# A change to a kernel

A Trainium2 kernel in raw Bass. Each change is traced through the code before it is run; then its result is given, and at the end why.

## The inputs

From the reference program:

~~~python
D_MODEL = 1024
BATCH = 1
SEQ = 256
DEPTH = 1
MEM_LEN = 256
EPS = 1e-5
NEG = -1e30
RET_HEADS = 4
RET_DK = 64
RET_DV = 128
RET_CHUNK = 128
MOBA_HEADS = 8
MOBA_HD = 64
MOBA_BLOCK = 256
MOBA_TOPK = 3
MOBA_QCHUNK = 32
MEM_HEADS = 4
MEM_HD = 128
N_BRANCH = 3
N_EXPERTS = 32
TOP_K = 4
D_FF = D_MODEL
SWIGLU_LIMIT = 7.0
SWIGLU_ALPHA = 1.702
MOE_BLOCK = 256
RET_Q = RET_HEADS * RET_DK
RET_V = RET_HEADS * RET_DV
MOBA_W = MOBA_HEADS * MOBA_HD
MEM_W = MEM_HEADS * MEM_HD
IN_SPLITS = (RET_Q, RET_Q, RET_V, RET_V, MOBA_W, MOBA_W, MOBA_W, MEM_W, N_BRANCH * D_MODEL)
D_IN = sum(IN_SPLITS)
SPLIT_POINTS = tuple(int(v) for v in np.cumsum(IN_SPLITS)[:-1])
kernel_name = "hybrid_retention_moba_memory_moe"
_drawn_inputs = setup_inputs
def setup_inputs(seed: int = 0) -> dict:
    key = jax.random.key(seed)
    ks = jax.random.split(key, 24)
    f32 = jnp.float32
    def nrm(k, shape, fan_in):
        return jax.random.normal(k, shape, f32) * (fan_in ** -0.5)
    def gain(k, shape):
        return 1.0 + 0.02 * jax.random.normal(k, shape, f32)
    L = DEPTH
    return {
        "x": jax.random.normal(ks[0], (BATCH, SEQ, D_MODEL), f32),
        "mem": jax.random.normal(ks[1], (BATCH, MEM_LEN, D_MODEL), f32),
        "g_mix": gain(ks[2], (L, D_MODEL)),
        "w_in": nrm(ks[3], (L, D_MODEL, D_IN), D_MODEL),
        "b_gate": 0.01 * jax.random.normal(ks[4], (L, N_BRANCH * D_MODEL), f32),
        "g_ret_out": gain(ks[5], (L, RET_DV)),
        "g_moba_q": gain(ks[6], (L, MOBA_HD)),
        "g_moba_k": gain(ks[7], (L, MOBA_HD)),
        "g_mem": gain(ks[8], (L, D_MODEL)),
        "w_mem_kv": nrm(ks[9], (L, D_MODEL, 2 * MEM_W), D_MODEL),
        "g_mem_q": gain(ks[10], (L, MEM_HD)),
        "g_mem_k": gain(ks[11], (L, MEM_HD)),
        "w_br_ret": nrm(ks[12], (L, RET_V, D_MODEL), RET_V),
        "w_br_moba": nrm(ks[13], (L, MOBA_W, D_MODEL), MOBA_W),
        "w_br_mem": nrm(ks[14], (L, MEM_W, D_MODEL), MEM_W),
        "w_out": nrm(ks[15], (L, D_MODEL, D_MODEL), D_MODEL),
        "g_ffn": gain(ks[16], (L, D_MODEL)),
        "w_router": nrm(ks[17], (L, D_MODEL, N_EXPERTS), D_MODEL),
        "b_router": 0.01 * jax.random.normal(ks[18], (L, N_EXPERTS), f32),
        "w_mlp1": nrm(ks[19], (L, N_EXPERTS, D_MODEL, 2 * D_FF), D_MODEL),
        "b_mlp1": 0.01 * jax.random.normal(ks[20], (L, N_EXPERTS, 2 * D_FF), f32),
        "w_mlp2": nrm(ks[21], (L, N_EXPERTS, D_FF, D_MODEL), D_FF),
        "b_mlp2": 0.01 * jax.random.normal(ks[22], (L, N_EXPERTS, D_MODEL), f32),
    }
def setup_inputs(seed=0):
    import zlib
    import numpy as np
    out = dict(_drawn_inputs(seed))
    spreads = {}
    factors = {'b_gate': 3.87,
     'g_moba_q': 11.473,
     'g_moba_k': 2.851,
     'g_mem': 4.56,
     'g_mem_q': 2.995,
     'g_mem_k': 2.812,
     'b_mlp1': 21.599,
     'b_mlp2': 24.789,
     'g_ret_out': 5.028,
     'b_router': 3.814,
     'g_ffn': 2.829}
    for name, (base, spread) in spreads.items():
        noise = np.random.default_rng([zlib.crc32(name.encode()), seed]).standard_normal(out[name].shape)
        drawn = base * np.exp(spread * noise) if base else spread * noise
        out[name] = __import__('jax').numpy.asarray(drawn.astype(out[name].dtype))
    for name, factor in factors.items():
        out[name] = (out[name] * factor).astype(out[name].dtype)
    return out
~~~

## The kernel

This version passes the check below. Parts that the changes do not touch are left out, as marked.

~~~python
import concourse.bass as bass
from concourse import mybir
from contextlib import ExitStack
F32 = mybir.dt.float32
F32R = mybir.dt.float32r
BF16 = mybir.dt.bfloat16
I32 = mybir.dt.int32
U32 = mybir.dt.uint32
ALU = mybir.AluOpType
ACT = mybir.ActivationFunctionType
AX = mybir.AxisListType
P = 128
S = 256
TT = S // P
D = 1024
KC = D // P
EPS = 1e-5
RET_H, RET_DK, RET_DV = 4, 64, 128
MOBA_H, MOBA_HD = 8, 64
MEM_H, MEM_HD = 4, 128
NE = 32
# ... lines 22 to 24 left out
SL = 64
# ... lines 26 to 33 left out
GI = {name: i for i, (name, _) in enumerate(GROUPS)}
# ... lines 35 to 88 left out
SCORE_COLS = [slice(0, P), slice(P, 384)]
RQK_BANKS = (0, 1, 4, 5)
HEADS = [("moba", h) for h in range(MOBA_H)] + [("mem", h) for h in range(MEM_H)]
# ... lines 92 to 96 left out
def schedule():
# ... lines 98 to 116 left out
    for s, g in enumerate(SLOTS):
# ... lines 118 to 122 left out
        done = [out_block(a) for a in (2 * s - 4, 2 * s - 3) if 0 <= a < MOBA_H]
# ... lines 124 to 145 left out
    steps += [("split", rest.pop(0)), ("split", rest.pop(0)), ("half", "out0")]
    steps += [("group", "out1")] + tasks(*[("xT", t, 0) for t in tiles])
    steps += [("half", "out1")] + tasks(*[("xT", t, 1) for t in tiles]) + [("route",)]
    assert not rest and sorted(s[1] for s in steps if s[0] == "split") == SPLIT_UNITS
    return steps
LATE = [("cnt",), ("off",), ("tabT",), ("tab",)]
B2_ITEM = 6
UP_BANK = 6
END = IU
SCATTER_BEHIND = range(1, 7)
LATE_END = 5
# ... lines 157 to 164 stand in the diff
RI = {n: i + 1 for i, n in enumerate(ROUTE)}
STEPS = schedule()
TASKS = {s[1:]: n for n, s in enumerate([s for s in STEPS if s[0] == "task"])}
N_TASKS = len(TASKS)
def host_constants():
# ... lines 170 to 174 left out
    for h in range(RET_H):
        lg = np.log1p(-np.exp2(-5.0 - h))
        d = np.where(diff >= 0, np.exp(np.maximum(diff, 0) * lg), 0.0) * RET_DK ** -0.5
# ... lines 178 to 180 left out
    for tt in range(TT):
# ... lines 182 to 197 left out
def build(nc, a, out):
    ctx = ExitStack()
    with ctx:
        def sem(name):
            return ctx.enter_context(nc.semaphore(name))
# ... lines 203 to 206 left out
        V = {"cv": sb("V_cv", [P, TT, 512], scope=low)}
# ... lines 208 to 227 left out
        mT = hT
# ... lines 229 to 276 left out
        SG = sb("SG", [P, TT, SL])
# ... lines 278 to 285 left out
        lg = sb("lg", [P, TT, NE])
# ... lines 287 to 293 left out
        X = sb("X", [P, TT, D])
# ... lines 295 to 299 left out
        ident, before, ones, slotn = (misc[:, i * P:(i + 1) * P] for i in range(4))
# ... lines 301 to 304 left out
        fold = misc[:, 4 * P + 64:4 * P + 96]
        fourfold = misc[0:NE, 4 * P + 96:4 * P + 96 + P]
        brt = sb("brt", [P, NE])
        gains = sb("gains", [P, 4 * KC + 5])
        gcol = gains[:, 0:2 * KC]
        fcol = gains[:, 2 * KC:3 * KC]
        qgain = gains[:, 3 * KC:3 * KC + 5]
        rowgain = gains[:, 3 * KC + 5:].rearrange("p (h c o) -> p h c o", h=2, o=1)
        stat = sb("stat", [P, 3, 16 * len(NORMS)])
# ... lines 314 to 317 left out
        v8 = sb("v8", [P, TT, 8])
        i8 = sb("i8", [P, TT, 8], U32)
        i8f = sb("i8f", [P, TT, 8])
        nv = sb("nv", [P, TT])
        mg0, posm0 = sb("mg0", [P, TT], BF16), sb("posm0", [P, TT])
# ... lines 323 to 325 left out
        parts_lg = ohw[:, :, :, :].rearrange("p t k e -> p (t k e)")
# ... lines 327 to 331 left out
        before16, ones16 = (shared[:, 256:512].bitcast(BF16)[:, i * P:(i + 1) * P] for i in range(2))
        wr = shared[:, 0:256].rearrange("p (k e) -> p k e", e=NE)
# ... lines 334 to 344 left out
        xT = hx[:, :, :].rearrange("p t (k s) -> p (t k) s", s=S)
# ... lines 346 to 353 left out
        PS = ctx.enter_context(nc.psum_tensor("PS", [P, 4096], F32))
        banks = [PS[:, i * 512:(i + 1) * 512] for i in range(8)]
# ... lines 356 to 364 left out
        first_ga, pos0_done, pos_done = sem("first_ga"), sem("pos0_done"), sem("pos_done")
# ... lines 366 to 372 left out
        mem_in, const_in, table_in, bcast_in, b1_in, b2_in = (sem(n) for n in ("mem_in", "const_in", "table_in", "bcast_in", "b1_in", "b2_in"))
        unit_used = sem("unit_used")
        task_done = sem("task_done")
        pair_free = [sem(f"pair_free{i}") for i in range(2)]
        bank_read = [sem(f"bank_read{i}") for i in range(4)]
        sq_done, sd_done = sem("sq_done"), sem("sd_done")
        rs_done = sem("rs_done")
        ss_done = sem("ss_done")
# ... lines 381 to 383 left out
        sig_done = sem("sig_done")
        y_done = sem("y_done")
        x2_done = sem("x2_done")
# ... lines 387 to 392 stand in the diff
        wh_done, wl_done = sem("wh_done"), sem("wl_done")
        hTh_done, hTl_done = sem("hTh_done"), sem("hTl_done")
        part_high = sem("part_high")
        bias_in, bsel_in = sem("bias_in"), sem("bsel_in")
        rout = sem("rout")
        rexp = sem("rexp")
        b1h, b1l, b1_cut = sem("b1h"), sem("b1l"), sem("b1_cut")
        zeroed = sem("zeroed")
        up_used, down_used = sem("up_used"), sem("down_used")
        sg_done = sem("sg_done")
# ... lines 403 to 414 left out
        N_CONST, N_BCAST = 1, 2
# ... lines 416 to 419 left out
        def mix_high_part(m):
            return mix_hi[HI_SLOT[SPLIT_UNITS.index(m)]]
        def in_sbuf(eng, key):
            n = TASKS[key]
            eng.wait_ge(bank_read[n % 4], n // 4 + 1)
# ... lines 425 to 430 stand in the diff
            return bank_read[TASKS[key] % 4]
        def pair_sem(g):
            return pair_free[GI[g] % 2]
# ... lines 434 to 464 left out
        def _(sp):
# ... lines 466 to 498 left out
            for m, (g, hk) in enumerate(UNITS):
# ... lines 500 to 555 left out
                if m == 3:
                    sp.dma_start(misc[:, :], a["misc"]).then_inc(const_in, 16)
                    for t in range(TT):
                        sp.dma_start(X[:, t, :], a["x"][0, t * P:(t + 1) * P, :]).then_inc(x_half[t], 16)
# ... lines 560 to 565 left out
            sp.wait_ge(task_done, TASKS[("yT", 1, TT - 1)] + 1)
# ... lines 567 to 574 left out
            first_row(5, 0)
            load_w1_row(FIRST_IN[6], 1, ring[6][:, FF2:2 * FF2], ring_in[6])
            sp.wait_ge(unit_used, N_MIX)
# ... lines 578 to 584 stand in the diff
                if kind == "up":
                    sp.wait_ge(up_used, W1U * j + u + 1)
                else:
                    sp.wait_ge(down_used, W2U * j + u + 1)
            for n, load in enumerate(LOADS[:-IU]):
# ... lines 590 to 652 left out
        def _(pool):
            def normalised(h):
# ... lines 655 to 658 left out
                for it in range(TT):
                    cols = SCORE_COLS[it] if HEADS[h][0] == "moba" else slice(it * S, (it + 1) * S)
                    ins = pool.tensor_scalar(probs[h % 4][:, cols], probs[h % 4][:, cols], smx[:, 3, 2 * h + it:2 * h + it + 1], None, ALU.mult)
                ins.then_inc(norm_done, 1)
# ... lines 663 to 665 left out
            pool.tensor_copy(before16, before).then_inc(zeroed, 1)
            pool.tensor_copy(ones16, ones).then_inc(zeroed, 1)
            pool.wait_ge(zeroed, 2)
            for q in range(4):
                for half in range(2):
                    pool.memset(half_rows[32 * q:32 * q + 32, half * SL:(half + 1) * SL], float(q % 2 == half)).then_inc(zeroed, 1)
        @block.scalar
        def _(act):
            def roots(name, count, n):
                i = NORMS.index(name)
                act.wait_ge(sq_done, sum(SQUARES[:i + 1]))
                if SUMS[i]:
# ... lines 678 to 683 stand in the diff
                act.wait_ge(ss_done, sum(SUMS[:i + 1]))
                act.wait_ge(eps2_done, 1 + (name == "ck"))
                for t in range(TT):
                    cols = slice(16 * i + t * heads, 16 * i + (t + 1) * heads)
                    ins = act.activation(stat[:, 1, cols], stat[:, 0, cols], ACT.Sqrt, bias=eps2[:, e + t:e + t + 1], scale=1.0 / n)
                ins.then_inc(sd_done, 1)
            def row_squares(name, src):
                i = NORMS.index(name)
                for t in range(TT):
                    if sum(SQUARES[:i]) + t:
                        act.wait_ge(sq_done, sum(SQUARES[:i]) + t)
                    act.activation(sq, src[:, t, :], ACT.Square,
                                   accum_out=stat[:, 0, 16 * i + t:16 * i + t + 1]).then_inc(sq_done, 1)
# ... lines 697 to 711 left out
            for step in STEPS:
# ... lines 713 to 733 left out
                elif step[0] == "exp":
# ... lines 735 to 740 left out
                    for it in range(TT):
                        cols = SCORE_COLS[it] if HEADS[h][0] == "moba" else slice(it * S, (it + 1) * S)
                        act.activation(pr[:, cols], (pr if HEADS[h][0] == "moba" else b)[:, cols], ACT.Exp,
                                       bias=smx[:, 1, 2 * h + it:2 * h + it + 1],
                                       accum_out=smx[:, 2, 2 * h + it:2 * h + it + 1]).then_inc(exp_done, 1)
                elif step[0] == "group":
                    g = step[1]
                    P2 = pair[GI[g] % 2]
# ... lines 749 to 763 left out
                    elif g in V:
# ... lines 765 to 774 left out
                        for t in range(TT):
                            scale = rx_sq[:, t:t + 1] if g == "rv" else stat[:, 2, 16 * norm + t:16 * norm + t + 1]
                            ins = act.activation(V[g][:, t, :], P2[:, t, :], ACT.Copy, scale=scale)
# ... lines 778 to 781 left out
                else:
# ... lines 783 to 790 left out
                    elif kind == "pT":
                        h = key[1]
                        n = 384 if HEADS[h][0] == "moba" else 512
                        act.wait_ge(task_done, TASKS[key] + 1)
                        if h >= 4:
                            act.wait_ge(task_done, TASKS[("pv",) + out_block(h - 4)] + 1)
                        act.activation(PT[h % 4][:, 0:n], b[:, 0:n], ACT.Copy).then_inc(read_sem(key), 1)
                    elif kind == "pv":
                        br, c = key[1:]
                        act.wait_ge(task_done, TASKS[key] + 1)
                        act.activation(oTp[br][0][:, c, :], b[:, 0:S], ACT.Copy).then_inc(part_high, 1)
                    elif kind == "oT":
                        br, t = key[1:]
                        act.wait_ge(task_done, TASKS[key] + 1)
                        act.activation(oTp[br][0][:, :, t * P:(t + 1) * P], b.rearrange("p (c s) -> p c s", s=P), ACT.Copy,
                                       scale=qgain[:, 4:5]).then_inc(part_high, 1)
                    elif kind == "yT":
                        n, t = key[1:]
                        act.wait_ge(task_done, TASKS[key] + 1)
                        act.activation(hTh[:, 4 * n:4 * n + 4, t * P:(t + 1) * P], b.rearrange("p (c s) -> p c s", s=P),
                                       ACT.Copy).then_inc(part_high, 1)
                    elif kind == "xT":
# ... lines 813 to 825 stand in the diff
                    act.wait_ge(b1_in, 64)
                    act.wait_ge(b1l, 1)
                    act.activation(b1s[:, :], b1raw[:, :], ACT.Copy).then_inc(b1h, 1)
# ... lines 829 to 838 stand in the diff
            def first_gathered_rows():
                for c, b, gathered, copied in ((0, banks[3], first_ga, first_rows), (2, banks[6], ga_pe, rows_act)):
                    act.wait_ge(gathered, 1)
                    act.activation(R[:, :].rearrange("p (x c) -> p x c", c=4)[:, :, c:c + 2],
                                   b[:, 0:256].rearrange("p (x c) -> p x c", c=2), ACT.Copy).then_inc(copied, 1)
            def slot_weights():
                act.wait_ge(rout, RI["nv"])
                for t in range(TT):
                    act.activation(e4[:, t, :], v8[:, t, 0:4], ACT.Exp, bias=nv[:, t:t + 1],
                                   accum_out=se[:, t:t + 1]).then_inc(rexp, 1)
                load_table(ACT.Sigmoid, 3)
            def output_rows(i):
                act.wait_ge(down_used, W2U * (i + 1))
                act.activation(Y[:, :], banks[2], ACT.Copy).then_inc(yc, 1)
            def scatter_matrix(i):
                act.wait_ge(st_pe, i + 1)
                act.activation(ST[:, :], banks[6][:, 0:S], ACT.Copy).then_inc(st_act, 1)
# ... lines 856 to 900 left out
        def _(dve):
            def linked(ins, s, value):
                ins.then_inc(s, 1)
                dve.wait_ge(s, value)
            def reciprocal_roots(name, count):
                i = NORMS.index(name)
                dve.wait_ge(sd_done, i + 1)
                linked(dve.reciprocal(stat[:, 2, 16 * i:16 * i + count], stat[:, 1, 16 * i:16 * i + count]), rs_done, i + 1)
                return stat[:, 2, 16 * i:16 * i + count]
            def row_roots(name):
                i, e = NORMS.index(name), TT * (name == "mem")
                reciprocal_roots(name, TT)
                sd = stat[:, 1, 16 * i:16 * i + TT]
                dve.scalar_tensor_tensor(eps2[:, e:e + TT], sd, EPS, sd, ALU.mult, ALU.mult).then_inc(eps2_done, 1)
            def with_gain(src, k0, k1, c):
                dve.tensor_tensor(hTf[:, k0:k1, :], src[:, k0:k1, :],
# ... lines 917 to 922 stand in the diff
                                      ALU.is_equal, ALU.mult).then_inc(sg_done, 1)
            def bias_rows(i):
                dve.tensor_scalar(BL[:, :], half_rows[:, :], bsel[:, bass.ds(i, 1)], None, ALU.mult).then_inc(sg_done, 1)
            def mix_low(m):
                k = SPLIT_UNITS.index(m)
# ... lines 928 to 933 left out
            for i, (k0, k1) in enumerate(PIECES):
# ... lines 935 to 938 left out
            for step in STEPS:
# ... lines 940 to 953 left out
                if step[0] == "sums":
                    h = step[1]
                    cols = slice(2 * h, 2 * h + 2)
# ... lines 957 to 965 left out
                if step[0] in ("group", "half", "evac"):
# ... lines 967 to 969 left out
                    P2 = pair[GI[g] % 2]
                    free = pair_sem(g)
                    rx = stat[:, 2, 0:TT]
                    if g == "rqk":
# ... lines 974 to 977 left out
                        for c in (0, 2):
                            b = RQK_BANKS[c]
                            ins = dve.tensor_copy(qTs[g][:, c:c + 2, :],
# ... lines 981 to 1003 left out
                    elif g.startswith("gate"):
# ... lines 1005 to 1007 left out
                        for t in range(TT):
                            ins = dve.scalar_tensor_tensor(gate_homes[i][:, t, :], P2[:, t, :], rx[:, t:t + 1], gate_bias[:, 512 * i:512 * i + 512],
                                                           ALU.mult, ALU.add)
                            if t:
                                ins.then_inc(free, 1)
                    elif g.startswith("br_"):
                        n, br = int(g[-1]), g[3:-1]
                        gate = 2 * {"ret": 0, "moba": 1, "mem": 2}[br] + n
                        half = slice(512 * n, 512 * n + 512)
                        dve.wait_ge(unit_used, UNITS_DONE[GI[g]])
                        dve.wait_ge(sig_done, gate + 2)
                        if br == BRANCH_ORDER[0][1]:
                            dve.tensor_tensor(y[:, :, half], P2, gate_homes[gate][:, :, :], ALU.mult).then_inc(free, 1)
                        else:
                            gated = gate_homes[gate][:, :, :]
                            linked(dve.tensor_tensor(gated, P2, gated, ALU.mult), free, GI[g] // 2 + 1)
                            k = 2 * n + (br == BRANCH_ORDER[-1][1]) + 1
                            if k % 2:
                                first = f"br_{BRANCH_ORDER[0][1]}{n}"
                                dve.wait_ge(pair_sem(first), GI[first] // 2 + 1)
                            linked(dve.tensor_tensor(y[:, :, half], y[:, :, half], gated, ALU.add), y_done, k)
                    elif g.startswith("out"):
# ... lines 1030 to 1041 stand in the diff
                done = read_sem(key)
                blocks = b.rearrange("p (c s) -> p c s", s=P)
                if kind == "qT":
                    g, t = key[1:]
                    dst = qTs[g][:, :, t * P:(t + 1) * P]
                    dve.wait_ge(task_done, TASKS[key] + 1)
                    c = ("mq", "mk", "cq", "ck").index(g)
                    scale = {"mq": MOBA_HD ** -0.5, "cq": MEM_HD ** -0.5}.get(g, 1.0)
                    dve.tensor_scalar(dst, blocks, qgain[:, c:c + 1], scale, ALU.mult, ALU.mult).then_inc(done, 1)
                elif kind == "ret_s":
                    h = key[1]
                    dve.wait_ge(task_done, TASKS[key] + 1)
# ... lines 1054 to 1056 left out
                    if h >= 2:
                        dve.wait_ge(task_done, TASKS[("ret_o", h // 2 - 1)] + 1)
                    dve.tensor_tensor(retS[h % 2], b[:, 0:384], decay[:, 384 * h:384 * h + 384], ALU.mult).then_inc(done, 1)
# ... lines 1060 to 1070 left out
                elif kind == "sc":
                    h = key[1]
                    hh, moba = HEADS[h][1], HEADS[h][0] == "moba"
                    cols = slice(2 * h, 2 * h + 2)
# ... lines 1075 to 1087 left out
                    else:
                        linked(dve.tensor_reduce(smx[:, 0, cols], b.rearrange("p (t s) -> p t s", s=S), AX.X, ALU.max),
                               max_done, 2 * h + 1)
                        dve.tensor_scalar(smx[:, 1, cols], smx[:, 0, cols], -1.0, None, ALU.mult).then_inc(max_done, 1)
                elif kind == "pv":
                    br, c = key[1:]
                    dve.wait_ge(part_high, PARTS.index(key) + 1)
                    dve.tensor_tensor(oTp[br][1][:, c, :], b[:, 0:S], oTp[br][0][:, c, :].bitcast(F32), ALU.subtract).then_inc(done, 1)
                elif kind in ("oT", "yT"):
                    t = key[2]
                    dve.wait_ge(part_high, PARTS.index(key) + 1)
# ... lines 1099 to 1103 left out
                    if key[1] == "ret":
                        dve.wait_ge(pair_sem("gate5"), GI["gate5"] // 2 + 1)
                        dve.scalar_tensor_tensor(low_part, blocks, qgain[:, 4:5], high_part.bitcast(F32), ALU.mult, ALU.subtract)\
                            .then_inc(done, 1)
                    else:
# ... lines 1109 to 1150 stand in the diff
                                      i8f[:, t, 0:4].rearrange("p (k o) -> p k o", o=1).to_broadcast([P, 4, NE]),
                                      ALU.is_equal).then_inc(rout, 1)
                dve.tensor_scalar(nv[:, :], v8[:, :, 0], -1.0, None, ALU.mult).then_inc(rout, 1)
                first_gathered(0, banks[4], first_xt, first_xg)
                dve.wait_ge(rout, RI["oh1"])
                for t in range(TT):
                    dve.tensor_reduce(MG[:, t, :], oh[:, t, :, :].rearrange("p k e -> p e k"), AX.X, ALU.add).then_inc(rout, 1)
                first_gathered(2, banks[5], xt_pe, xg)
                dve.wait_ge(rexp, TT)
                linked(dve.reciprocal(se[:, TT:2 * TT], se[:, 0:TT]), rout, RI["rse"])
                linked(dve.tensor_tensor(e4[:, :, :], e4[:, :, :],
                                         se[:, TT:2 * TT].rearrange("p (t o) -> p t o", o=1).to_broadcast([P, TT, 4]), ALU.mult),
                       rout, RI["w4"])
                for t in range(TT):
                    dve.tensor_tensor(ohw[:, t, :, :], oh[:, t, :, :],
                                      e4[:, t, :].rearrange("p (k o) -> p k o", o=1).to_broadcast([P, 4, NE]),
                                      ALU.mult).then_inc(rout, 1)
                dve.wait_ge(rout, RI["ow1"])
                for t in range(TT):
                    dve.tensor_reduce(G[:, t, :], ohw[:, t, :, :].rearrange("p k e -> p e k"), AX.X, ALU.add).then_inc(rout, 1)
# ... lines 1171 to 1187 left out
            def add(i, q):
                t, n = q // 2, q % 2
                dve.wait_ge(sc_pe, 4 * i + (q + 1))
                half = slice(512 * n, 512 * n + 512)
# ... lines 1192 to 1195 left out
            def late_task(key):
                kind, b, done = key[0], late_bank(key), late_read[LATE.index(key) % 2]
# ... lines 1198 to 1261 left out
            dve.wait_ge(rout, RI["bsel"])
# ... lines 1263 to 1266 left out
            for q in range(4):
                add(j - 2, q)
# ... lines 1269 to 1273 left out
            dve.tensor_copy(Y2[0:SL, :], banks[0][0:SL, :]).then_inc(last_rows, 1)
            for t in range(TT):
                dve.wait_ge(sc_pe, 4 * (j - 1) + 2 * t + 2)
                dve.tensor_tensor(acc[:, t, 512:D], acc[:, t, 512:D], banks[LAST_BANK[t, 1]], ALU.add).then_inc(end_dve, 1)
        @block.tensor
        def _(pe):
# ... lines 1280 to 1289 stand in the diff
            unit = 0
            for step in STEPS:
                if step[0] in ("split", "exp", "sums", "silu", "gates", "evac", "route"):
                    continue
                if step[0] in ("group", "half", "rest"):
# ... lines 1295 to 1300 left out
                    if g == "rqk":
                        for k in range(KC):
                            w = raw[k // 4][:, :].rearrange("p (k n) -> p k n", k=4)[:, k % 4, :]
                            if k in PIECE_AT:
                                pe.wait_ge(hTf_done, PIECE_AT.index(k) + 1)
# ... lines 1306 to 1347 left out
                    for t, hk in order:
                        m = unit + hk
                        if t == 0:
                            pe.wait_ge(wl_done, SPLIT_UNITS.index(m) + 1)
                        for kk in range(4):
                            k = 4 * hk + kk
                            rows = slice(t * P, (t + 1) * P)
                            wh = mix_high_part(m)[:, :].rearrange("p (k n) -> p k n", k=4)[:, kk, :]
                            wl = rest[m % MIX_RING][:, :].rearrange("p (k n) -> p k n", k=4)[:, kk, :]
                            pe.matmul(pair[gi_ % 2][:, t, :], parts[0][:, k, rows], wh, start=(k == 0), stop=False)
                            pe.matmul(pair[gi_ % 2][:, t, :], parts[0][:, k, rows], wl, start=False, stop=False)
                            mm = pe.matmul(pair[gi_ % 2][:, t, :], parts[1][:, k, rows], wh, start=False, stop=(k == kc - 1))
                        if t == 1:
# ... lines 1361 to 1366 stand in the diff
                key = step[1:]
                kind, b, n = key[0], bank(key), TASKS[key]
                if n >= 4:
                    pe.wait_ge(bank_read[n % 4], n // 4)
                def transposes(src, blocks=4):
                    for c in range(blocks):
                        mm = pe.transpose(b[:, c * P:(c + 1) * P], src(c), ident)
                    return mm
# ... lines 1375 to 1432 left out
                elif kind == "pv":
# ... lines 1434 to 1440 left out
                    for jt in range(TT):
                        q0 = P * jt if br == "moba" else 0
                        for i, a in enumerate(heads):
# ... lines 1444 to 1451 left out
                    nn, t = key[1:]
                    pe.wait_ge(y_done, 2 * nn + 2)
                    mm = transposes(lambda c: y[:, t, nn * 512 + c * P:nn * 512 + (c + 1) * P])
# ... lines 1455 to 1489 stand in the diff
                pe.matmul(banks[2][:, NE:2 * NE], ones, MG[:, 0, :], start=True, stop=False)
                pe.matmul(banks[2][:, NE:2 * NE], before, MG[:, 1, :], start=False, stop=True).then_inc(pos_done, 1)
            def late_task(key):
                kind, b, n = key[0], late_bank(key), LATE.index(key)
# ... lines 1494 to 1498 left out
                elif kind == "tabT":
                    pe.wait_ge(rout, RI["g1"])
                    for t in range(TT):
                        pe.transpose(b[0:NE, t * P:(t + 1) * P], posm[:, t, :], ident)
                        mm = pe.transpose(b[0:NE, S + t * P:S + (t + 1) * P], G[:, t, :], ident)
                elif kind == "off":
                    pe.wait_ge(rout, RI["n"])
# ... lines 1506 to 1613 left out
            def body(j):
# ... lines 1615 to 1648 left out
                    scatter_transposes(j - 1)
                token_transposes(j + 1)
                act_transposes(j, banks[5])
# ... lines 1652 to 1659 stand in the diff
            n_items = number_of_items(pe)
            with pe.Fori(LOOPED, n_items - 1) as j:
                body(j)
            j = n_items - 1
            pe.wait_ge(xg, j + 1)
            for u in range(W1U):
# ... lines 1666 to 1669 left out
                if u in (1, 2):
                    t = u - 1
                    pe.matmul(banks[LAST_BANK[t, 0]], ident, acc[:, t, 0:512], start=True, stop=False)
# ... lines 1673 to 1682 left out
            def last_pair(item):
                for n in range(2):
                    half = (n + item) % 2
# ... lines 1686 to 1714 left out
def kernel(x, mem, g_mix, w_in, b_gate, g_ret_out, g_moba_q, g_moba_k, g_mem, w_mem_kv, g_mem_q, g_mem_k, w_br_ret, w_br_moba,
# ... lines 1716 to 1722 left out
    cols = [arrays[n][0].reshape(KC, P).T for n in ("g_mix", "g_mem", "g_ffn")]
    rows = arrays["g_ffn"][0].reshape(2, P, 4).transpose(1, 0, 2).reshape(P, KC)
    cols += [np.tile(arrays[n][0], P // arrays[n].shape[1])[:, None] for n in ("g_moba_q", "g_moba_k", "g_mem_q", "g_mem_k", "g_ret_out")]
# ... lines 1726 to 1739 left out
~~~

## The check

Each version is built for the chip and then run in the instruction-level simulator with its race detector on. The run must end, and the outputs must be finite and agree with the reference within bounds. A version can fail by a data race, a semaphore race, a deadlock, NaN or inf, wrong values, a read of memory that it has not written, or a refusal by the build. The simulator fills memory that was never written with NaN and refuses most reads of bytes that still belong to an earlier tile.

## Change 1, to the kernel above

~~~diff
--- before.py
+++ after.py
@@ -157,8 +157,8 @@
 LATE_AT = {3: LATE[0:1], 4: LATE[1:3], LATE_END: LATE[3:]}
 NORMS = ["x", "mq", "mk", "mem", "cq", "ck", "ret0", "ret1", "x2"]
 SQUARES = [2, 1, 1, 2, 1, 1, 1, 1, 4]
-SUMS = [0, 1, 1, 0, 1, 1, 1, 1, 1]
-ROUTE = ["lg0", "lg1", "max0", "max1", "mg0", "mi0", "mi1", "pm0", "if", "oh0", "oh1", "nv", "m0", "m1", "rse", "w4", "ow0", "ow1",
+SUMS = [0, 1, 1, 0, 1, 1, 1, 1, 0]
+ROUTE = ["lg0", "max0", "mga", "lg1", "max1", "mgb", "pma", "pmb", "mi0", "mi1", "if", "oh0", "oh1", "nv", "m0", "m1", "rse", "w4", "ow0", "ow1",
          "g0", "g1", "pm", "g3", "n", "off", "offr", "s1", "s2", "s3", "t1", "t2", "u1", "u2", "u3", "si", "sz",
          "posi", "gi", "bsel", "it"]
 PARTS = [s[1:] for s in schedule() if s[0] == "task" and s[1] in ("pv", "oT", "yT")]
@@ -387,6 +387,8 @@
         silu_done = sem("silu_done")
         lg_parts, lg_copied = sem("lg_parts"), sem("lg_copied")
         row0_done, logits_done = sem("row0_done"), sem("logits_done")
+        wr_scaled, first_turned = sem("wr_scaled"), sem("first_turned")
+        x2_bias, x2_sd, x2_rs = sem("x2_bias"), sem("x2_sd"), sem("x2_rs")
         late_done = sem("late_done")
         late_read = [sem(f"late_read{i}") for i in range(2)]
         warm = sem("warm")
@@ -425,6 +427,8 @@
         def late_in_sbuf(eng, key):
             n = LATE.index(key)
             eng.wait_ge(late_read[n % 2], n // 2 + 1)
+        turned_last = [banks[7][:, 0:2 * P], banks[0][:, 0:2 * P]]
+        logit_parts, logits_in, places_in = (banks[2], banks[4]), (banks[3], banks[5]), (banks[3], banks[7])
         def late_bank(key):
             return banks[6 + LATE.index(key) % 2]
         def read_sem(key):
@@ -578,7 +582,7 @@
             load_apart(APART[0], 0, 0)
             first_row(5, 1)
             load_w1_row(FIRST_IN[6], 0, ring[6][:, 0:FF2], first_half[FIRST_IN[6]])
-            sp.wait_ge(lg_parts, 1)
+            sp.wait_ge(lg_parts, TT)
             load_apart_row(APART[0], 1, hview[:, 0:FF2])
             def used(load):
                 kind, j, u = load
@@ -678,6 +682,12 @@
                     act.wait_ge(ss_done, sum(SUMS[:i + 1]))
                 act.activation(stat[:, 1, 16 * i:16 * i + count], stat[:, 0, 16 * i:16 * i + count], ACT.Sqrt,
                                bias=eps, scale=1.0 / n).then_inc(sd_done, 1)
+            def x2_root(t):
+                i = 16 * NORMS.index("x2") + t
+                act.wait_ge(sq_done, sum(SQUARES[:-1]) + TT + t + 1)
+                act.wait_ge(x2_bias, 1)
+                act.activation(stat[:, 1, i:i + 1], stat[:, 1, 8 + TT + t:9 + TT + t], ACT.Sqrt,
+                               bias=stat[:, 2, 8 + t:9 + t], scale=1.0 / D).then_inc(x2_sd, 1)
             def head_roots(name, heads, n):
                 i, e = NORMS.index(name), TT * (name == "ck")
                 act.wait_ge(sq_done, sum(SQUARES[:i + 1]))
@@ -813,13 +823,10 @@
                         t, kk = key[1:]
                         act.wait_ge(task_done, TASKS[key] + 1)
                         if t == 0:
-                            for c in range(4):
-                                ins = act.activation(mT[:, 4 * kk + c, t * P:(t + 1) * P], b[:, c * P:(c + 1) * P], ACT.Copy,
-                                                     scale=fcol[:, 4 * kk + c:4 * kk + c + 1])
-                            ins.then_inc(read_sem(key), 1)
+                            act.activation(mT[:, 4 * kk:4 * kk + 4, 0:P], b.rearrange("p (c s) -> p c s", s=P),
+                                           ACT.Copy).then_inc(read_sem(key), 1)
                         if (t, kk) == (1, 1):
-                            act.wait_ge(ss_done, sum(SUMS))
-                            roots("x2", TT, D)
+                            x2_root(1)
                             load_table(ACT.Exp, 2)
                 if step == ("group", "br_moba0"):
                     act.wait_ge(task_done, TASKS[("pv",) + out_block(NH - 1)] + 1)
@@ -829,10 +836,12 @@
                 if step == ("group", "br_mem1"):
                     load_table(ACT.Sqrt, 1)
                 for n, t in {("half", "out0"): [(0, 0), (0, 1)], ("half", "out1"): [(1, 0)], ("task", "xT", 0, 1): [(1, 1)]}.get(step, []):
-                    act.wait_ge(x2_done, TT * n + t + 1)
+                    act.wait_ge(x2_done, TT * n + t + 1 + (n * t))
                     act.wait_ge(sq_done, sum(SQUARES[:-1]) + TT * n + t)
                     act.activation(squares[:, :], X[:, t, 512 * n:512 * n + 512], ACT.Square,
                                    accum_out=stat[:, 1, 8 + TT * n + t:9 + TT * n + t]).then_inc(sq_done, 1)
+                    if (n, t) == (1, 0):
+                        x2_root(0)
             def gathered_rows(i):
                 act.wait_ge(ga_pe, i + 1)
                 act.activation(R[:, :], banks[3], ACT.Copy).then_inc(rows_act, 1)
@@ -917,6 +926,10 @@
                                   gcol[:, c + k0:c + k1].rearrange("p (c o) -> p c o", o=1).to_broadcast([P, k1 - k0, S]),
                                   ALU.mult).then_inc(hTf_done, 1)
             rx2 = stat[:, 2, 16 * NORMS.index("x2"):16 * NORMS.index("x2") + TT]
+            def x2_reciprocal(t):
+                i = 16 * NORMS.index("x2") + t
+                dve.wait_ge(x2_sd, t + 1)
+                dve.reciprocal(rx2[:, t:t + 1], stat[:, 1, i:i + 1]).then_inc(x2_rs, 1)
             def gather_matrix(i):
                 for t in range(TT):
                     dve.tensor_scalar(SG[:, t, :], slotn[:, 0:SL], posi[:, t, bass.ds(i, 1)], rx2[:, t:t + 1],
@@ -1030,12 +1043,24 @@
                         n = int(g[-1])
                         half = slice(512 * n, 512 * n + 512)
                         rows = {("half", "out0"): [0, 1], ("half", "out1"): [0, 1]}.get(step, [])
+                        if step == ("half", "out1"):
+                            dve.wait_ge(sq_done, sum(SQUARES[:-1]) + TT)
+                            dve.tensor_scalar(stat[:, 2, 8:8 + TT], stat[:, 1, 8:8 + TT], 1.0 / D, EPS, ALU.mult, ALU.add).then_inc(x2_bias, 1)
+                            dve.wait_ge(zeroed, 10)
+                            dve.wait_ge(bsel_in, 16)
+                            bias_rows(0)
                         for t in rows:
                             if n == 1 and t == 0:
                                 dve.wait_ge(row0_done, 1)
                             else:
                                 dve.wait_ge(unit_used, UNITS_DONE[GI[g]])
-                            dve.tensor_tensor(X[:, t, half], X[:, t, half], P2[:, t, :], ALU.add).then_inc(x2_done, 1)
+                            if (n, t) == (1, 1):
+                                x2_reciprocal(0)
+                                for c in range(2):
+                                    cols = slice(512 + 256 * c, 768 + 256 * c)
+                                    dve.tensor_tensor(X[:, t, cols], X[:, t, cols], P2[:, t, 256 * c:256 * c + 256], ALU.add).then_inc(x2_done, 1)
+                            else:
+                                dve.tensor_tensor(X[:, t, half], X[:, t, half], P2[:, t, :], ALU.add).then_inc(x2_done, 1)
                     continue
                 key = step[1:]
                 kind, b = key[0], bank(key)
@@ -1109,42 +1134,40 @@
                         dve.tensor_tensor(low_part, blocks, high_part.bitcast(F32), ALU.subtract).then_inc(done, 1)
                 elif kind == "xT":
                     t, kk = key[1:]
-                    if t == 1:
+                    if (t, kk) == (1, 0):
                         dve.wait_ge(task_done, TASKS[key] + 1)
-                        dve.tensor_tensor(mT[:, 4 * kk:4 * kk + 4, P:S], blocks,
-                                          fcol[:, 4 * kk:4 * kk + 4].rearrange("p (c o) -> p c o", o=1).to_broadcast([P, 4, P]),
-                                          ALU.mult).then_inc(done, 1)
-                    if (t, kk) == (1, 0):
+                        dve.tensor_copy(mT[:, 0:4, P:S], blocks).then_inc(done, 1)
                         dve.wait_ge(bcast_in, 16 * N_BCAST)
+                        dve.tensor_tensor(wr, wr, fcol.rearrange("p (k o) -> p k o", o=1).to_broadcast([P, KC, NE]), ALU.mult)\
+                            .then_inc(wr_scaled, 1)
                     if (t, kk) == (1, 1):
-                        dve.wait_ge(sq_done, sum(SQUARES))
-                        i = NORMS.index("x2")
-                        dve.tensor_tensor(stat[:, 0, 16 * i:16 * i + TT], stat[:, 1, 8:8 + TT], stat[:, 1, 10:10 + TT], ALU.add)\
-                            .then_inc(ss_done, 1)
-                        dve.wait_ge(lg_parts, 1)
-                        dve.tensor_copy(parts_lg, banks[2][:, 0:S]).then_inc(lg_copied, 1)
-                        reciprocal_roots("x2", TT)
+                        dve.wait_ge(first_turned, 1)
+                        dve.tensor_copy(mT[:, 4:6, P:S], turned_last[0].rearrange("p (c s) -> p c s", s=P))
+                        dve.wait_ge(task_done, TASKS[key] + 1)
+                        dve.tensor_copy(mT[:, 6:8, P:S], turned_last[1].rearrange("p (c s) -> p c s", s=P)).then_inc(done, 1)
+                        for tt in range(TT):
+                            dve.wait_ge(lg_parts, tt + 1)
+                            dve.tensor_copy(parts_lg[:, tt * P:(tt + 1) * P], logit_parts[tt][:, 0:P]).then_inc(lg_copied, 1)
+                        x2_reciprocal(1)
             def route():
                 r = stat[:, 2, 16 * NORMS.index("x2"):]
-                dve.wait_ge(zeroed, 10)
-                dve.wait_ge(bsel_in, 16)
-                bias_rows(0)
-                dve.wait_ge(logits_done, 1)
-                for t in range(TT):
-                    dve.scalar_tensor_tensor(lg[:, t, :], banks[3][:, t * NE:(t + 1) * NE], r[:, t:t + 1], brt[:, :],
-                                             ALU.mult, ALU.add).then_inc(rout, 1)
-                dve.wait_ge(rout, RI["lg1"])
-                for t in range(TT):
-                    dve.max(v8[:, t, :], lg[:, t, :]).then_inc(rout, 1)
-                dve.wait_ge(rout, RI["max1"])
-                dve.tensor_tensor(mg0[:, :], lg[:, :, 0], v8[:, :, 3], ALU.is_ge).then_inc(rout, 1)
+                for t, (logit, largest) in enumerate((("lg0", "max0"), ("lg1", "max1"))):
+                    dve.wait_ge(logits_done, t + 1)
+                    dve.wait_ge(x2_rs, t + 1)
+                    linked(dve.scalar_tensor_tensor(lg[:, t, :], logits_in[t][:, 0:NE], r[:, t:t + 1], brt[:, :], ALU.mult, ALU.add),
+                           rout, RI[logit])
+                    linked(dve.max(v8[:, t, :], lg[:, t, :]), rout, RI[largest])
+                    dve.tensor_tensor(mg0[:, t:t + 1], lg[:, t, 0:1], v8[:, t, 3:4], ALU.is_ge).then_inc(rout, 1)
+                for t, (chosen, place) in enumerate((("mga", "pma"), ("mgb", "pmb"))):
+                    dve.wait_ge(rout, RI[chosen])
+                    dve.wait_ge(pos0_done, t + 1)
+                    linked(dve.scalar_tensor_tensor(posm0[:, t:t + 1], places_in[t][:, P:P + 1], 1.0, mg0[:, t:t + 1], ALU.add, ALU.mult),
+                           rout, RI[place])
+                    dve.tensor_scalar(SG[:, t, :], slotn[:, 0:SL], posm0[:, t:t + 1], rx2[:, t:t + 1],
+                                      ALU.is_equal, ALU.mult).then_inc(sg_done, 1)
                 for t in range(TT):
                     dve.max_index(i8[:, t, :], v8[:, t, :], lg[:, t, :]).then_inc(rout, 1)
-                dve.wait_ge(pos0_done, 1)
-                linked(dve.scalar_tensor_tensor(posm0[:, :], banks[3][:, P:P + TT], 1.0, mg0[:, :], ALU.add, ALU.mult), rout, RI["pm0"])
-                for t in range(TT):
-                    dve.tensor_scalar(SG[:, t, :], slotn[:, 0:SL], posm0[:, t:t + 1], rx2[:, t:t + 1],
-                                      ALU.is_equal, ALU.mult).then_inc(sg_done, 1)
+                dve.wait_ge(rout, RI["mi1"])
                 linked(dve.tensor_copy(i8f[:, :, :], i8[:, :, :]), rout, RI["if"])
                 for t in range(TT):
                     dve.tensor_tensor(oh[:, t, :, :], iota32.rearrange("p (o e) -> p o e", o=1).to_broadcast([P, 4, NE]),
@@ -1280,10 +1303,16 @@
             def keep_warm(count, b):
                 for _ in range(count):
                     pe.transpose(b[:, 0:P], ident, ident)
-            def biases(i):
+            def biases(i, halves=(0, 1)):
                 pe.wait_ge(sg_done, 3 * (i + 1) if not isinstance(i, int) or i else 1)
-                for n in range(2):
+                for n in halves:
                     pe.matmul(up_sums(i)[:, n * 512:(n + 1) * 512], BL[:, :], b1s[:, n * 512:(n + 1) * 512], start=True, stop=False)
+            def logits(t, kk):
+                for g in range(4):
+                    mm = pe.matmul(logit_parts[t][g * NE:(g + 1) * NE, 0:P], wr[:, 4 * kk + g, :], mT[:, 4 * kk + g, t * P:(t + 1) * P],
+                                   start=(kk == 0), stop=(kk == 1))
+                if kk == 1:
+                    mm.then_inc(lg_parts, 1)
             pe.wait_ge(warm, 2)
             for n in [P] * 9 + [SL]:
                 pe.matmul(banks[7][:, 0:n], warm_tile, warm_tile[:, 0:n], start=True, stop=True)
@@ -1361,6 +1390,10 @@
                             mm.then_inc(unit_used, 1)
                         elif g == "out1" and hk == units[-1]:
                             mm.then_inc(row0_done, 1)
+                            pe.wait_ge(wr_scaled, 1)
+                            for tt in range(TT):
+                                in_sbuf(pe, ("xT", tt, 0))
+                            logits(1, 0)
                     if step[0] == "half":
                         unit += kc // 4
                     continue
@@ -1455,35 +1488,34 @@
                 elif kind == "xT":
                     t, kk = key[1:]
                     pe.wait_ge(x2_done, TT * kk + t + 1)
-                    mm = transposes(lambda c: X[:, t, (4 * kk + c) * P:(4 * kk + c + 1) * P])
+                    if (t, kk) == (1, 1):
+                        for half in range(2):
+                            for c in range(2):
+                                k = 4 + 2 * half + c
+                                mm = pe.transpose(turned_last[half][:, c * P:(c + 1) * P], X[:, t, k * P:(k + 1) * P], ident)
+                            if half == 0:
+                                mm.then_inc(first_turned, 1)
+                                pe.wait_ge(x2_done, 5)
+                    else:
+                        mm = transposes(lambda c: X[:, t, (4 * kk + c) * P:(4 * kk + c + 1) * P])
                 mm.then_inc(task_done, 1)
-                if key[0] == "xT" and key[2] == 1:
-                    kk = key[1]
-                    if kk == 1:
-                        keep_warm(7, banks[0])
-                    for t in range(TT):
-                        in_sbuf(pe, ("xT", t, kk))
-                    if kk == 0:
-                        pe.wait_ge(bcast_in, 16 * N_BCAST)
-                        pe.wait_ge(x2_done, TT)
-                    for g in range(4):
-                        mm = pe.matmul(banks[2][g * NE:(g + 1) * NE, 0:S], wr[:, 4 * kk + g, :], mT[:, 4 * kk + g, :],
-                                       start=(kk == 0), stop=(kk == 1))
-                    if kk == 1:
-                        mm.then_inc(lg_parts, 1)
-                        keep_warm(4, banks[0])
-                        pe.wait_ge(lg_copied, 1)
-                        for t in range(TT):
-                            mm = pe.matmul(banks[3][:, t * NE:(t + 1) * NE], parts_lg[:, t * P:(t + 1) * P], fold,
-                                           start=True, stop=True)
-                        mm.then_inc(logits_done, 1)
-                        pe.wait_ge(b1h, 1)
-                        biases(0)
-                        keep_warm(2, banks[2])
-            def first_positions():
-                pe.wait_ge(rout, RI["mg0"])
-                pe.matmul(banks[3][:, P:P + TT], before16, mg0[:, :], start=True, stop=False)
-                pe.matmul(banks[3][:, P + 1:P + TT], ones16, mg0[:, 0:1], start=False, stop=True).then_inc(pos0_done, 1)
+            def first_routing():
+                in_sbuf(pe, ("xT", 0, 1))
+                logits(0, 0)
+                logits(0, 1)
+                in_sbuf(pe, ("xT", 1, 1))
+                logits(1, 1)
+                for t in range(TT):
+                    pe.wait_ge(lg_copied, t + 1)
+                    pe.matmul(logits_in[t][:, 0:NE], parts_lg[:, t * P:(t + 1) * P], fold, start=True, stop=True).then_inc(logits_done, 1)
+                pe.wait_ge(b1h, 1)
+                biases(0, (0,))
+                pe.wait_ge(rout, RI["mga"])
+                pe.matmul(places_in[0][:, P:P + 1], before16, mg0[:, 0:1], start=True, stop=True).then_inc(pos0_done, 1)
+                pe.matmul(places_in[1][:, P:P + 1], ones16, mg0[:, 0:1], start=True, stop=False)
+                pe.wait_ge(rout, RI["mgb"])
+                pe.matmul(places_in[1][:, P:P + 1], before16, mg0[:, 1:2], start=False, stop=True).then_inc(pos0_done, 1)
+                biases(0, (1,))
             def positions():
                 pe.wait_ge(rout, RI["m1"])
                 pe.matmul(banks[2][:, 0:NE], before, MG[:, 0, :], start=True, stop=True)
@@ -1652,8 +1684,8 @@
                 biases(j + 1)
                 if later and not (isinstance(j, int) and j in SCATTER_BEHIND):
                     scatter(j - 1)
-            first_positions()
-            keep_warm(3, banks[2])
+            first_routing()
+            keep_warm(1, banks[2])
             first_gather()
             for j in range(LOOPED):
                 body(j)
~~~

### Trace

1. The diff in order.
   - `SUMS` loses its last entry. `ROUTE` gets mga, mgb, pma, pmb and a new order.
   - Five semaphores: `wr_scaled`, `first_turned`, `x2_bias`, `x2_sd`, `x2_rs`.
   - Bank names: `turned_last` (7, 0), `logit_parts` (2, 4), `logits_in` (3, 5), `places_in` (3, 7).
   - The SP queue waits for `lg_parts` of `TT`.
   - ScalarE: `x2_root(t)`, a plain copy for xT(0,·), a new count for the last square.
   - VectorE: `x2_reciprocal`, bias rows and `x2_bias` moved into half out1, the last X add split in two, the router gain moved from `mT` to `wr`, and `route` per token tile.
   - TensorE: `biases` by halves, `logits(t, kk)`, one early call inside out1, xT(1,1) split over two banks, `first_routing`.

2. Arithmetic of the gain. Formerly `mT` carried `fcol[:, k]`; now `wr[:, k, :]` is multiplied by `fcol` broadcast over NE. Both have partition p and chunk k as the contraction index, so the product is unchanged. `wr` is scaled after `dve.wait_ge(bcast_in, 16 * N_BCAST)`, so its DMA has landed, and `brt` is covered too. TensorE's first read follows `pe.wait_ge(wr_scaled, 1)`.

3. Can that wait deadlock? The steps run group out1, xT(0,0), xT(1,0), half out1, xT(0,1), xT(1,1). VectorE scales `wr` in xT(1,0), before it enters half out1. TensorE asks for it beside `row0_done`. The count of `row0_done` in the passing code makes sense only if that point is in the half step, so both transposes have been issued. `in_sbuf` for xT(0,0) is met by ScalarE and for xT(1,0) by VectorE, both earlier in their streams. No cycle appears.

4. `x2_done` counts: out0 gives 1, 2; out1 t=0 gives 3; t=1 gives 4 and 5. ScalarE's wait `TT * n + t + 1 + (n * t)` gives 1, 2, 3, 5, each the last write of the read region. TensorE's xT waits are 2 for (1,0), 3 for (0,1), 4 for (1,1). At 4 columns 512:768 of X are ready, exactly chunks k=4, 5. The next pair, k=6, 7, follows `pe.wait_ge(x2_done, 5)`.

5. Norm. `sum(SQUARES[:-1])` is 10; the squares finish at 11, 12, 13, 14. VectorE waits for 12 and writes `stat[:, 2, 8:10]` as sum/D + EPS. `x2_root(0)` waits for 13 and `x2_bias`; `x2_root(1)` for 14. Each computes Sqrt(second/D + first/D + EPS), the old value. VectorE's `x2_reciprocal(0)` sits before the t=1 add and needs `x2_sd` 1. ScalarE reaches it after the t=0 add, which is already issued, so it does not wait on itself. The square (1,1) comes after, in task xT(0,1). Exp is loaded only after `x2_root(1)`, so Sqrt stays in the active table.

6. Does any remaining wait need the removed increments? The printed waits on `sd_done` and `rs_done` for x2 went with `reciprocal_roots("x2", TT)`, and the ScalarE wait for `sum(SUMS)` is gone. Left-out lines cannot be judged.

7. PSUM banks. The old wait for `x2_done` of TT before using bank 2 fits out0's pair being 2, 3 and out1's being 0, 1, with tasks on 4 to 7. The last four tasks then take 4, 5, 6, 7 if the count is a multiple of four, which the naming of bank 7 suggests; `bank` itself is left out.
   - `logits(1, 0)` writes bank 4 after xT(0,0) was read. No later task takes bank 4.
   - `turned_last[1]` is bank 0: X row 0 was read out by count 3.
   - VectorE reads bank 7 on `first_turned` while TensorE writes bank 0, a different bank.
   - Bank 2 for `logits(0, ·)` follows count 5, so out0 is long evacuated.
   - Banks 3 and 5 for `logits_in` are free: out0 evacuated, and xT(1,0) read by `in_sbuf`.

8. Accumulation. `logits` opens a group with `start=(kk == 0)` on each 32-partition quadrant, and the Trainium skill's PSUM page makes the cleared zone bank × written quadrants, so the four groups are independent. In bank 4, the kk=0 partial sums survive until kk=1, as nothing else starts there. `lg_parts` counts 1 for tile 0, 2 for tile 1; VectorE waits `tt + 1`, and the SP overwrite of `hview` waits for both.

9. Route counts: lg0 1, max0 2, mga 3, lg1 4, max1 5, mgb 6, pma 7, pmb 8, mi0 9, mi1 10, if 11. Issue order on VectorE matches this list: the loop gives 1 to 6, the second loop 7 and 8, `max_index` 9 and 10, the wait for mi1, then the copy 11. oh0, oh1, nv follow as 12, 13, 14. Every dependent same-engine read (`max`, `is_ge`, `posm0`, SG) has a linked wait before it, so the skill's warning that the drain does not protect a read after a write is met.

10. Places. TensorE writes bank 3 column 128 after mga = 3, by which time lg0's read of bank 3 is complete. VectorE may then be reading bank 5 for lg1. Column 128 of bank 7 gets ones·mg0[0], then, after mgb, before·mg0[1] with `start=False`: the same sum as the old second column. `pos0_done` runs 1, 2 and VectorE waits `t + 1`.

11. Does `biases(0, (1,))` overwrite bank 7 before pmb is read? `up_sums` is left out, and `UP_BANK = 6` raises the doubt. But `first_gathered_rows` reads banks 3 and 6 and `first_gathered` reads 4 and 5, all written after the biases and before the first up sums end; bank 2 is warmed after the old `biases(0)`. Two adjacent banks clear of 2 to 6 leave only 0 and 1. So the halves land on bank 0 (read out before `in_sbuf` of xT(1,1)) and bank 1 (read out by count 5). The suspicion closes on that inference.

12. SG and bias rows. `bias_rows(0)` still increments `sg_done` first, so `biases` waits on 1 and the two SG writes make 3. Its waits `zeroed` 10 and `bsel_in` 16 now come before the logits. If `bsel` were loaded behind the SP wait on `lg_parts`, this would hang; that load is in left-out lines, and nothing printed puts it there.

13. Operands. `mg0[:, t:t+1]` is a legal BF16 output, the Sqrt bias is an fp32 [P, 1] column, the `wr` product is SBUF only, and no instruction takes two PSUM inputs. The VectorE copies of `mT` before the increment are in order on one queue, and the increment sits on the last.

14. Weighing: no fault is found in the printed lines. The riskiest new access is TensorE's bias write and places write near VectorE's read of bank 7, closed by `up_sums` lying off bank 7 and by `dve.wait_ge(pos0_done, t + 1)`. Next is the earlier `bsel_in` wait. The forecast is a pass, with remaining doubt in unseen lines.

Verdict before the run: it passes the check (chance of passing: 80 in 100).

### Result

The version passed the check. It also gave the right result on a Trainium2 chip.

## Why change 1 passed

A near version failed with a data race:

~~~text
PsumBankConflict: PSUM bank conflict (core 0): PE WRITE(PS) and the earlier DVE READ(PS) both use PSUM bank 5, partitions 0-31, and nothing orders them: the earlier instruction is DVE instruction #185 and engine PE is only synchronized with DVE instructions through #184.
[cut]
~~~

From that version to this one:

~~~diff
--- before.py
+++ after.py
@@ -429,5 +429,5 @@
             eng.wait_ge(late_read[n % 2], n // 2 + 1)
         turned_last = [banks[7][:, 0:2 * P], banks[0][:, 0:2 * P]]
-        logit_parts, logits_in = (banks[2], banks[4]), (banks[3], banks[5])
+        logit_parts, logits_in, places_in = (banks[2], banks[4]), (banks[3], banks[5]), (banks[3], banks[7])
         def late_bank(key):
             return banks[6 + LATE.index(key) % 2]
@@ -1162,5 +1162,5 @@
                     dve.wait_ge(rout, RI[chosen])
                     dve.wait_ge(pos0_done, t + 1)
-                    linked(dve.scalar_tensor_tensor(posm0[:, t:t + 1], logits_in[t][:, P:P + 1], 1.0, mg0[:, t:t + 1], ALU.add, ALU.mult),
+                    linked(dve.scalar_tensor_tensor(posm0[:, t:t + 1], places_in[t][:, P:P + 1], 1.0, mg0[:, t:t + 1], ALU.add, ALU.mult),
                            rout, RI[place])
                     dve.tensor_scalar(SG[:, t, :], slotn[:, 0:SL], posm0[:, t:t + 1], rx2[:, t:t + 1],
@@ -1512,8 +1512,8 @@
                 biases(0, (0,))
                 pe.wait_ge(rout, RI["mga"])
-                pe.matmul(logits_in[0][:, P:P + 1], before16, mg0[:, 0:1], start=True, stop=True).then_inc(pos0_done, 1)
-                pe.matmul(logits_in[1][:, P:P + 1], ones16, mg0[:, 0:1], start=True, stop=False)
+                pe.matmul(places_in[0][:, P:P + 1], before16, mg0[:, 0:1], start=True, stop=True).then_inc(pos0_done, 1)
+                pe.matmul(places_in[1][:, P:P + 1], ones16, mg0[:, 0:1], start=True, stop=False)
                 pe.wait_ge(rout, RI["mgb"])
-                pe.matmul(logits_in[1][:, P:P + 1], before16, mg0[:, 1:2], start=False, stop=True).then_inc(pos0_done, 1)
+                pe.matmul(places_in[1][:, P:P + 1], before16, mg0[:, 1:2], start=False, stop=True).then_inc(pos0_done, 1)
                 biases(0, (1,))
             def positions():
~~~

The version could most easily have broken in `first_routing`. After `pe.wait_ge(rout, RI["mga"])`, a wait for 3, TensorE issues the `ones16` matmul. VectorE's next instruction after mga is lg1, which reads `logits_in[1]`, bank 5. Count 3 says nothing of lg1, whose count is 4.

The line that keeps it right is `places_in = (banks[3], banks[7])`. The second place now goes to bank 7, whose last VectorE read is the `turned_last[0]` copy. That copy stands ahead of the copy carrying `done`, for which TensorE waits in `in_sbuf(pe, ("xT", 1, 1))`. Bank 3 is safe because lg0 is linked before mga.

The near version wrote `logits_in[1][:, P:P + 1]`. Its message names a PE write and an earlier DVE read in bank 5, with PE synchronised only through #184. Likely #184 is mga, #185 is lg1 and the write is the `ones16` matmul. Column 128 does not overlap lg1's columns 0 to 31, but the rule, in the message and on the Trainium skill's PSUM page, goes by bank and 32-partition quadrant. By that page the two accesses, if they overlapped in time, would raise a collision on a chip; no chip run of the near version is shown.

The trace in hindsight. Step 10 decided it: it places lg1's possible read of bank 5 beside the `ones16` write and sees that the write goes to bank 7. It leaves out why bank 7 is free of VectorE's earlier copy; `in_sbuf` of xT(1,1) is the reason. Step 14 credits `pos0_done`, but that orders VectorE's place read after TensorE's write and does not guard lg1.

Recounted, one wording is false: step 1 says that `SUMS` loses its last entry, but that entry only turns from 1 to 0 and the list keeps nine entries. Nothing later rests on it.

Step 3 (the place of `row0_done`), step 7 (the bank assignment) and step 11 (`up_sums` on banks 0 and 1) rest on left-out lines. The pass agrees with them and settles that the `wr_scaled` and `bsel_in` waits do not hang; it does not print the banks.

To carry over. When a batched PSUM step is split per tile and TensorE starts on an earlier semaphore count, list which VectorE reads that count leaves unfinished, and check each new matmul's bank and quadrants against them even where the columns differ.
